# A change to a kernel

A Trainium2 kernel in Tile. Each change is traced through the code before it is run; then its result is given, and at the end why.

## The inputs

From the reference program:

~~~python
D_MODEL = 1024
BATCH = 1
SEQ = 256
DEPTH = 2
HEAD_DIM = 64
FOX_HEADS = 8
FOX_WIDTH = FOX_HEADS * HEAD_DIM
DIFF_HEADS = 4
DIFF_QK_WIDTH = DIFF_HEADS * 2 * HEAD_DIM
DIFF_V_DIM = 2 * HEAD_DIM
DIFF_V_WIDTH = DIFF_HEADS * DIFF_V_DIM
IN_SPLIT_SIZES = (FOX_WIDTH, FOX_WIDTH, FOX_WIDTH, FOX_HEADS, DIFF_QK_WIDTH, DIFF_QK_WIDTH, DIFF_V_WIDTH, D_MODEL, D_MODEL)
IN_SPLIT_POINTS = tuple(int(p) for p in np.cumsum(IN_SPLIT_SIZES)[:-1])
N_IN = int(sum(IN_SPLIT_SIZES))
FOX_V_OFFSET = 2 * FOX_WIDTH
DIFF_V_OFFSET = 3 * FOX_WIDTH + FOX_HEADS + 2 * DIFF_QK_WIDTH
BLOCK_Q = 128
REL_BUCKETS = 32
REL_MAX_DISTANCE = 128
FGATE_BIAS_INIT = 3.0
D_FF = 2816
N_EXPERTS = 8
TOP_K = 2
D_FF_EXPERT = 3584
LN_EPS = 1e-5
SUBLN_EPS = 1e-5
DEEPNORM_ALPHA = (2.0 * DEPTH) ** 0.25
DEEPNORM_BETA = (8.0 * DEPTH) ** -0.25
N_DENSE = (DEPTH + 1) // 2
N_MOE = DEPTH // 2
kernel_name = 'hybrid_fox_diffattn_deepnorm_moe'
~~~

The reference program's inputs, by name, type and shape:

~~~text
x: float32 [1, 256, 1024]
ln_in_g: float32 [1024]
ln_in_b: float32 [1024]
w_in: float32 [2, 1024, 5128]
b_fgate: float32 [2, 8]
lam_q1: float32 [2, 64]
lam_k1: float32 [2, 64]
lam_q2: float32 [2, 64]
lam_k2: float32 [2, 64]
subln_g: float32 [2, 128]
w_branch_fox: float32 [2, 512, 1024]
w_branch_diff: float32 [2, 512, 1024]
w_out: float32 [2, 1024, 1024]
ln_mix_g: float32 [2, 1024]
ln_mix_b: float32 [2, 1024]
rel_bias: float32 [32, 4]
w_ffn_gate_up: float32 [1, 1024, 5632]
w_ffn_down: float32 [1, 2816, 1024]
w_router: float32 [1, 1024, 8]
w_expert_gate_up: float32 [1, 8, 1024, 7168]
w_expert_down: float32 [1, 8, 3584, 1024]
ln_ffn_g: float32 [2, 1024]
ln_ffn_b: float32 [2, 1024]
~~~

## The kernel

This version passes the check below. Parts that the changes do not touch are left out, as marked.

~~~python
import math
from contextlib import ExitStack
import numpy as np
import concourse.bass as bass
from concourse import mybir
F32 = mybir.dt.float32
F32R = mybir.dt.float32r
BF = mybir.dt.bfloat16
I32 = mybir.dt.int32
AF = mybir.ActivationFunctionType
OP = mybir.AluOpType
AX = mybir.AxisListType.X
D = 1024
S = 256
DEPTH = 2
KT = D // 128
FOX = 512
D_FF = 2816
FK = D_FF // 128
NE = 8
FE = 3584
ALPHA = (2.0 * DEPTH) ** 0.25
EPS = 1e-5
BIG = -1e30
C_FQ, C_FK, C_FV, C_FG = 0, 512, 1024, 1536
C_DQ, C_DK, C_DV, C_GA, C_GB = 1544, 2056, 2568, 3080, 4104
PW = 2048
# ... lines 28 to 48 left out
class Body:
    def __init__(self, ctx, tc, a):
        self.tc, self.nc, self.a = tc, tc.nc, a
        self.const = ctx.enter_context(tc.tile_pool(name="const", bufs=1))
        self.wp = ctx.enter_context(tc.tile_pool(name="wp", bufs=3))
        self.keep = ctx.enter_context(tc.tile_pool(name="keep", bufs=2))
        self.dram = ctx.enter_context(tc.tile_pool(name="scr", bufs=1, space=bass.MemoryType.DRAM))
        self.nraw, self.nw = 4, 3
        self.extra, self.turn = None, 0
    def bank(self, tag, bufs):
        return self.ps.tile([128, 512], F32, name=tag, tag=tag, bufs=bufs)
    def side(self, ctx, name):
        return ctx.enter_context(self.tc.tile_pool(name=name, bufs=1, side="right", reuse_waits="tile"))
    def banks(self, ctx, name, **banks):
        self.nb = banks
        self.ps = ctx.enter_context(self.tc.tile_pool(name=name, bufs=1, space=bass.MemoryType.PSUM, reuse_waits="tile"))
    def mm_bank(self):
        return self.bank("mm", self.nb["mm"])
    def tp_bank(self):
        return self.bank("tp", self.nb["tp"])
    def aux_bank(self):
        return self.bank("aux", self.nb["aux"])
    def o_bank(self):
        return self.bank("o", self.nb["o"])
    def sm_bank(self):
        return self.bank("sm", self.nb["sm"])
    def mm(self, out, lhsT, rhs, start, stop):
        self.nc.tensor.matmul(out, lhsT, rhs, start=start, stop=stop)
    def gran(self, name, dt=F32):
        return self.wk.tile([128, 1024], dt, name=name, tag="g", bufs=self.ng)
    def hgran(self, name, dt=F32):
        return self.keep.tile([128, 1024], dt, name=name, tag="hT", bufs=4)
    def hrow(self, name, dt=F32):
        return self.keep.tile([128, D], dt, name=name, tag="h", bufs=4)
    def raw(self):
        pool, n = self.wp, self.nraw
        if self.extra:
            self.turn = (self.turn + 1) % (self.nraw + self.extra[1])
            if self.turn >= self.nraw:
                pool, n = self.extra
        return pool.tile([128, PW], F32, name="raw", tag="raw", bufs=n)
    def piece(self, src, behind=False):
        nc = self.nc
        A, B = src.shape[1], src.shape[2]
        n = A * B
        raw = self.raw()
        nc.sync.dma_start(raw[:, :n].rearrange("p (a b) -> p a b", b=B), src)
        hi = self.wp.tile([128, PW], F32R, name="whi", tag="whi", bufs=self.nw)
        lo = self.wp.tile([128, PW], F32R, name="wlo", tag="wlo", bufs=self.nw)
        with ExitStack() as ctx:
            if behind:
                for ins in self.hold:
                    ctx.enter_context(self.tc.issue_after(ins.ins))
            self.split(hi[:, :n], lo[:, :n], raw[:, :n])
        return (hi[:, :n].rearrange("p (a b) -> p a b", b=B),
                lo[:, :n].rearrange("p (a b) -> p a b", b=B))
    def tok(self, out, xT, k0, w, t, c0, c1, first, last):
        wh, wl = w
        n = wh.shape[1]
        xh, xl = xT
        for i in range(n):
            h = xh(k0 + i, t)
            self.mm(out, h, wh[:, i, c0:c1], first and i == 0, False)
            self.mm(out, h, wl[:, i, c0:c1], False, False)
            self.mm(out, xl(k0 + i, t), wh[:, i, c0:c1], False, last and i == n - 1)
    def feat(self, out, xT, k0, w, c0):
        wh, wl = w
        n = wh.shape[1]
        xh, xl = xT
        for i in range(n):
            h = xh(k0 + i, None)
            self.mm(out, wl[:, i, c0:c0 + 128], h, i == 0, False)
            self.mm(out, wh[:, i, c0:c0 + 128], h, False, False)
            self.mm(out, wh[:, i, c0:c0 + 128], xl(k0 + i, None), False, i == n - 1)
    def split(self, hi, lo, src):
        return (self.nc.scalar.activation(hi, src, AF.Copy),
                self.nc.vector.tensor_sub(lo, src, hi.bitcast(F32)))
    def wide(self, name, gran):
        t = {}
        for part in "hl":
            for half in range(2):
                t[part, half] = gran(name + part + str(half), F32R)
        def get(part):
            def f(kt, tt):
                g = t[part, kt // 4]
                c = (kt % 4) * 256
                if tt is None:
                    return g[:, c:c + 256]
                return g[:, c + tt * 128:c + tt * 128 + 128]
            return f
        return t, (get("h"), get("l"))
    def put_T(self, parts, src, tt):
        b = self.tp_bank()
        for i in range(4):
            self.nc.tensor.transpose(b[:, i * 128:(i + 1) * 128], src[:, i * 128:(i + 1) * 128], self.ident)
        cut = [p.rearrange("p (k s) -> p k s", s=256)[:, :, tt * 128:(tt + 1) * 128] for p in parts]
        return self.split(cut[0], cut[1], b.rearrange("p (k s) -> p k s", s=128))
    def rsqrt(self, v, n):
        nc = self.nc
        y, q, m = (self.keep.tile([128, 4], F32, name=f"rs_{i}", bufs=4)[:, :n] for i in "yqm")
        nc.vector.tensor_scalar(y.bitcast(I32), v.bitcast(I32), -0.5, float(0x5F3759DF), op0=OP.mult, op1=OP.add)
        nc.vector.tensor_scalar(m, v, -0.5, None, op0=OP.mult)
        for _ in range(3):
            if n == 1:
                nc.vector.scalar_tensor_tensor(q, y, m, y, op0=OP.mult, op1=OP.mult)
            else:
                nc.vector.tensor_mul(q, y, y)
                nc.vector.tensor_mul(q, q, m)
            nc.vector.scalar_tensor_tensor(y, q, 1.5, y, op0=OP.add, op1=OP.mult)
        return y
    def gb_load(self, g, b, tag):
        nc = self.nc
        out = []
        for ap in (g, b):
            halves = []
            for hf in range(2):
                x = self.wk.tile([128, 512], F32, name="ln_gb", tag=tag[0], bufs=tag[1])
                nc.sync.dma_start(x, bass.AP(tensor=ap.tensor, offset=ap.offset + hf * 512, ap=[[0, 128], [1, 512]]))
                halves.append(x)
            out.append(halves)
        return out
    def ln_tile(self):
        return self.keep.tile([128, 2, 6], F32, name="ln_st", bufs=4)
    def ln_stats(self, r, st, hf):
        self.nc.vector.bn_stats(out=st[:, hf], in_=r[:, hf * 512:(hf + 1) * 512])
    def ln_apply(self, r, st, gb, then):
        nc = self.nc
        mv = self.keep.tile([128, 2], F32, name="ln_mv")
        nc.vector.bn_aggr(out=mv, in_=st)
        ve = self.keep.tile([128, 1], F32, name="ln_ve")
        nc.vector.tensor_scalar(ve, mv[:, 1:2], EPS, None, op0=OP.add)
        rstd = self.rsqrt(ve, 1)
        for hf in range(2):
            cs = slice(hf * 512, hf * 512 + 512)
            nc.vector.scalar_tensor_tensor(r[:, cs], r[:, cs], mv[:, 0:1], gb[0][hf], op0=OP.subtract, op1=OP.mult)
            nc.vector.scalar_tensor_tensor(r[:, cs], r[:, cs], rstd, gb[1][hf], op0=OP.mult, op1=OP.add)
            last = then(hf)
        return last
    def setup(self):
        nc, a, c = self.nc, self.a, self.const
        pool = nc.gpsimd
        def pattern(name, shape, dt, base_val, cmp, fill, base, step, mult, tag=None):
            if tag:
                x = self.wk.tile([128, 512], dt, name=name, tag=tag, bufs=2)[:, :shape[1]]
            else:
                x = c.tile(shape, dt, name=name)
            pool.memset(x, base_val)
            pool.affine_select(out=x, in_=x, compare_op=cmp, fill=fill, base=base,
                               pattern=[[step, shape[1]]], channel_multiplier=mult)
            return x
# ... lines 199 to 203 left out
        self.identb = c.tile([128, 128], BF, name="identb")
        nc.vector.tensor_copy(self.identb, self.ident)
        self.fold = c.tile([128, 64], F32, name="fold")
        nc.vector.tensor_add(self.fold, self.ident[:, 0:64], self.ident[:, 64:128])
        self.antir = c.tile([128, 128], F32R, name="antir")
        nc.vector.tensor_copy(self.antir, anti)
        self.maskb = c.tile([128, 128], BF, name="maskb")
        nc.vector.tensor_copy(self.maskb, mask)
        self.belowb = c.tile([128, 128], BF, name="belowb")
        nc.vector.tensor_copy(self.belowb, below)
        self.onesb = c.tile([128, 128], BF, name="onesb")
        pool.memset(self.onesb, 1.0)
        self.iota = c.tile([128, 128], F32, name="iota")
        pool.iota(self.iota, pattern=[[1, 128]], base=0, channel_multiplier=0,
                  allow_small_or_imprecise_dtypes=True)
        self.iota2 = c.tile([128, 128], F32, name="iota2")
        pool.iota(self.iota2, pattern=[[0, 2], [1, 64]], base=0, channel_multiplier=0,
                  allow_small_or_imprecise_dtypes=True)
        self.tri8 = c.tile([128, 8, 8], F32, name="tri8")
        pool.memset(self.tri8, 1.0)
# ... lines 224 to 226 left out
        for t in range(2):
            x = c.tile([128, 128], F32, name=f"lx{t}")
            pool.memset(x, 0.0)
            self.lx.append(x)
        self.rows = c.tile([128, 30], F32, name="rows")
        nc.gpsimd.dma_start(self.rows, a["c_rows"])
    def setup_bias(self):
        nc, a, c = self.nc, self.a, self.const
        rel = self.at.tile([32, 4], F32, name="rel", bufs=1)
        nc.gpsimd.dma_start(rel, a["rel_bias"])
        hot = self.wk.tile([128, 512], F32, name="hot", tag="p", bufs=2)
        nc.gpsimd.dma_start(hot[:32, :384], a["c_band"][0:32])
        far = self.wk.tile([128, 512], F32, name="far", tag="p", bufs=2)
        nc.gpsimd.dma_start(far[:4, :384], a["c_band"][32:36])
        b = self.mm_bank()
        self.mm(b[:4, :384], rel, hot[:32, :384], True, True)
        band = self.at.tile([128, 512], F32, name="band", tag="pT", bufs=2)
        nc.vector.tensor_add(band[:4, :384], b[:4, :384], far[:4, :384])
        scr = self.dram.tile([4, 384], F32, name="scr")
        nc.gpsimd.dma_start(scr, band[:4, :384])
# ... lines 247 to 249 left out
        hi = self.at.tile([128, 4, 256], F32R, name="bias_h", bufs=1)
        lo = self.at.tile([128, 4, 256], F32R, name="bias_l", bufs=1)
        self.split(hi.rearrange("p h k -> p (h k)"), lo.rearrange("p h k -> p (h k)"), full)
        self.bias = (hi, lo)
    def mixer_small(self, l):
        nc, a = self.nc, self.a
        def bc(ap, n, name):
            x = self.at.tile([128, n], F32, name=name, bufs=1)
            nc.gpsimd.dma_start(x, bass.AP(tensor=ap.tensor, offset=ap.offset, ap=[[0, 128], [1, n]]))
            return x
# ... lines 260 to 263 left out
        s2 = self.at.tile([128, 2], F32, name="lam_s", bufs=1)
# ... lines 265 to 268 left out
        neg = self.at.tile([128, 1], F32, name="lam_n", bufs=1)
# ... lines 270 to 272 left out
    def forget(self, x):
        nc = self.nc
        def tmp(i):
            return self.at.tile([128, 2, 8], F32, name=f"fg{i}", bufs=1)
# ... lines 277 to 293 left out
        ch = self.wk.tile([128, 512], F32R, name="cum_h", tag="p2", bufs=2)[:, :256]
        cl = self.wk.tile([128, 512], F32, name="cum_l", tag="p2", bufs=2)[:, :256]
        self.split(ch, cl, cum[:, :256])
        r = self.rows
        L = self.at.tile([128, 256], F32R, name="cum_L", bufs=1)
        R = self.at.tile([128, 256], F32, name="cum_R", bufs=1)
# ... lines 300 to 304 left out
        RA = []
# ... lines 306 to 311 left out
    def softmax(self, b, n, w, tag):
        nc = self.nc
        b3 = b.rearrange("p (n w) -> p n w", w=w)
        m = self.at.tile([128, 4], F32, name="sm_m", bufs=4)
        nc.vector.tensor_reduce(m[:, :n], b3, axis=AX, op=OP.max, negate=True)
        p = self.wk.tile([128, 512], F32, name="p", tag=tag, bufs=2)
        s = self.at.tile([128, 4], F32, name="sm_s", bufs=4)
        for i in range(n):
            nc.scalar.activation(p[:, i * w:(i + 1) * w], b3[:, i], AF.Exp, bias=m[:, i:i + 1],
                                 accum_out=s[:, i:i + 1])
        return p, s
    def blocks_T(self, p):
        b = self.tp_bank()
        for i in range(4):
            self.nc.tensor.transpose(b[:, i * 128:(i + 1) * 128], p[:, i * 128:(i + 1) * 128], self.ident)
        pT = self.at.tile([128, 512], F32, name="pT", tag="pT", bufs=2)
        self.nc.scalar.activation(pT, b, AF.Copy)
        return pT
    def mixer(self, l, xT):
# ... lines 331 to 342 left out
        fg = self.at.tile([128, 2, 8], F32, name="fg", bufs=1)
        for t in range(2):
            v["f", t] = self.at.tile([128, 512], F32, name="fv", tag="v", bufs=4)
# ... lines 346 to 349 left out
        def proj(nm, c0, scale):
            qk[nm] = self.gran(nm)
            for i in range(2):
                wpc = self.piece(w[:, :, c0 + 256 * i:c0 + 256 * i + 256])
                b = self.mm_bank()
                for j in range(2):
                    self.feat(b[:, j * 256:(j + 1) * 256], xT, 0, wpc, j * 128)
                nc.scalar.activation(qk[nm][:, i * 512:(i + 1) * 512], b, AF.Copy, scale=scale)
                yield
            qk[nm] = qk[nm].rearrange("p (j s) -> p j s", s=256)
        def values():
            dps = {}
            for i in range(2):
                wpc = self.piece(w[:, 4 * i:4 * i + 4, C_DV:C_DV + 512])
                for t in range(2):
                    if i == 0:
                        dps[t] = self.mm_bank()
                    self.tok(dps[t], xT, 4 * i, wpc, t, 0, 512, i == 0, i == 1)
                yield
            for t in range(2):
                v["d", t] = self.at.tile([128, 512], F32, name="dv", tag="v", bufs=4)
                nc.scalar.activation(v["d", t], dps[t], AF.Copy)
        def beside(main, side, skip):
            for n, _ in enumerate(main):
                if n >= skip:
                    next(side, None)
            for _ in side:
                pass
        for part in (proj("fq", C_FQ, 0.125), proj("fk", C_FK, 1.0)):
            for _ in part:
                pass
        L, RA = self.forget(fg)
        yts = {}
        def y_tile():
            return self.at.tile([128, 512], F32, name="y", tag="y", bufs=2)
        def y_T(half):
            if half not in yts:
                yts[half] = [self.gran("yT", F32R) for _ in range(2)]
            return yts[half]
        def fox():
            for t in range(2):
                o = self.o_bank()
                si = self.at.tile([128, 8], F32, name="fsum", bufs=2)
# ... lines 393 to 422 left out
        def diff():
            for t in range(2):
                o = self.o_bank()
                kw = 128 * (t + 1)
                for g, n in ([(0, 4)] if t == 0 else [(0, 2), (2, 2)]):
                    pp = []
                    for c in range(2):
# ... lines 430 to 437 left out
                        r = self.at.tile([128, 4], F32, name="sm_r", bufs=4)
# ... lines 439 to 458 left out
                ss = self.at.tile([128, 4], F32, name="ss", bufs=2)
# ... lines 460 to 471 left out
        def gating(i):
            for nm, c0 in (("a", C_GA), ("b", C_GB)):
                wpc = self.piece(w[:, :, c0 + 256 * i:c0 + 256 * i + 256])
                b = self.mm_bank()
                for j in range(2):
                    self.feat(b[:, j * 256:(j + 1) * 256], xT, 0, wpc, j * 128)
                nc.scalar.activation(gate[nm, i // 2][:, (i % 2) * 512:(i % 2) * 512 + 512], b, AF.Tanh, scale=0.5)
                yield
        beside(fox(), (z for part in (proj("dk", C_DK, 1.0), proj("dq", C_DQ, 0.125), values()) for z in part), 0)
# ... lines 481 to 487 left out
        for i in range(2):
            wpc = [self.piece(wb[j][:, :, 512 * i:512 * i + 512]) for j in range(2)]
            for jp in range(2):
                parts = []
                for br in range(2):
# ... lines 493 to 495 left out
                    m = self.wk.tile([128, 512], F32, name="mrg", tag=("p", "p2")[br], bufs=2)
# ... lines 497 to 509 left out
        first = nk % 4
# ... lines 511 to 515 left out
        def load(i, hf):
            k0, n = cuts[i]
            pcs[i, hf] = self.piece(w[:, k0:k0 + n, hf * 512:hf * 512 + 512])
        def go(i, hf, t):
            if i == 0:
                ps[t, hf] = self.aux_bank() if hf else self.mm_bank()
            last = i == len(cuts) - 1
            self.tok(ps[t, hf], xT, cuts[i][0], pcs[i, hf], t, 0, 512, i == 0, last)
            if last:
                cs = slice(hf * 512, hf * 512 + 512)
                self.nc.vector.scalar_tensor_tensor(r[t][:, cs], h[t][:, cs], ALPHA, ps[t, hf], op0=OP.mult, op1=OP.add)
                self.ln_stats(r[t], st[t], hf)
        def norm(t):
            if t == 0:
                out.extend(self.wide("hT", self.hgran))
            return self.ln_apply(r[t], st[t], gb,
                                 lambda hf: self.put_T([out[0][p, hf] for p in "hl"], r[t][:, hf * 512:(hf + 1) * 512], t))
# ... lines 533 to 546 left out
    def ffn(self, xT):
# ... lines 548 to 550 left out
        for i in range(11):
# ... lines 552 to 557 left out
            if i == 0:
                pcs = [self.piece(w[:, :, c0:c0 + 256], c0 > 0) for c0 in (0, D_FF)]
                for t in range(2):
# ... lines 561 to 563 left out
                    s = self.wk.tile([128, 512], F32, name="silu", tag="p", bufs=2)
# ... lines 565 to 579 left out
            s = self.wk.tile([128, 512], F32, name="silu", tag="p", bufs=2)
# ... lines 581 to 583 left out
            self.split(hg["h", i // 2][:, cs], hg["l", i // 2][:, cs], s)
        def get(part):
            def f(kt, t):
                c = (kt % 4) * 256 + t * 128
                return hg[part, kt // 4][:, c:c + 128]
            return f
        return get("h"), get("l")
    def route(self, xT, h):
        nc, a = self.nc, self.a
        V = nc.vector
        def small(name, shape, dt=F32):
            return self.wk.tile(shape, dt, name=name, bufs=1)
# ... lines 596 to 602 left out
        sel = small("sel", [128, 16])
        selb = small("selb", [128, 16], BF)
        posm = small("posm", [128, 16])
        cnt = small("cnt", [128, 8])
        hot = [self.wk.tile([128, 9, 128], F32, name=f"hot{t}", bufs=1) for t in range(2)]
        x0 = [self.mm_bank() for _ in range(2)]
        for t in range(2):
            ts = slice(8 * t, 8 * t + 8)
            b = self.aux_bank()
            for kt in range(KT):
                cs = slice(kt * 8, kt * 8 + 8)
                xh, xl = xT[0](kt, t), xT[1](kt, t)
                self.mm(b[:8, :128], wl[:, cs], xh, kt == 0, False)
                self.mm(b[:8, :128], wh[:, cs], xh, False, False)
                self.mm(b[:8, :128], wh[:, cs], xl, False, kt == KT - 1)
            lgT = self.wk.tile([8, 128], F32, name="lgT", bufs=2)
            V.tensor_copy(lgT, b[:8, :128])
            tb = self.aux_bank()
            nc.tensor.transpose(tb[:, 0:8], lgT, self.ident[:8, :8])
            V.tensor_copy(lg[:, t], tb[:, 0:8])
            eq = self.wk.tile([128, 64], F32, name="rk_eq", bufs=2)
            gt = self.wk.tile([128, 64], F32, name="rk_gt", bufs=2)
# ... lines 625 to 630 left out
            rank = self.wk.tile([128, 8], F32, name="rank", bufs=2)
            V.tensor_reduce(rank, gt.rearrange("p (e j) -> p e j", j=8), axis=AX, op=OP.add)
            V.tensor_scalar(selb[:, ts], rank, 2.0, None, op0=OP.is_lt)
            V.tensor_scalar(sel[:, ts], rank, 2.0, None, op0=OP.is_lt)
            pb = self.aux_bank()
            self.mm(pb[:, 0:8], self.belowb, selb[:, ts], True, t == 0)
            if t == 1:
                self.mm(pb[:, 0:8], self.onesb, selb[:, 0:8], False, True)
            V.scalar_tensor_tensor(posm[:, ts], pb[:, 0:8], 1.0, sel[:, ts], op0=OP.add, op1=OP.mult)
            V.tensor_scalar(posm[:, ts], posm[:, ts], -1.0, None, op0=OP.add)
            V.tensor_scalar(hot[t][:, 0], self.iota, posm[:, 8 * t + 7:8 * t + 8], None, op0=OP.is_equal)
            for kt in range(KT):
                self.mm(x0[kt // 4][:, (kt % 4) * 128:(kt % 4) * 128 + 128], h[t][:, kt * 128:(kt + 1) * 128],
                        hot[t][:, 0], t == 0 and kt % 4 == 0, t == 1 and kt % 4 == 3)
        x = [self.hgran("x" + p, F32R) for p in "hl"]
        for q in range(2):
            self.split(x[0][:, q * 512:q * 512 + 512], x[1][:, q * 512:q * 512 + 512], x0[q])
        yield hot, [lambda kt, _, g=g: g[:, kt * 128:(kt + 1) * 128] for g in x]
        pb = self.aux_bank()
        self.mm(pb[:, 0:8], self.onesb, selb[:, 0:8], True, False)
        self.mm(pb[:, 0:8], self.onesb, selb[:, 8:16], False, True)
        V.tensor_copy(cnt, pb[:, 0:8])
        m = small("rt_m", [128, 2])
        V.tensor_reduce(m, lg, axis=AX, op=OP.max, negate=True)
        comb = small("comb", [128, 2, 8])
        for t in range(2):
            nc.scalar.activation(comb[:, t], lg[:, t], AF.Exp, bias=m[:, t:t + 1])
        V.tensor_mul(comb.rearrange("p t e -> p (t e)"), comb.rearrange("p t e -> p (t e)"), sel)
        s = small("rt_s", [128, 2])
        V.tensor_reduce(s, comb, axis=AX, op=OP.add)
        V.reciprocal(s, s)
        V.tensor_tensor(comb, comb, s[:, :, None].to_broadcast([128, 2, 8]), op=OP.mult)
        key = small("key", [128, 8])
        V.scalar_tensor_tensor(key, cnt, 8.0, self.rows[:, 14:22], op0=OP.mult, op1=OP.add)
        cmp = small("cmp", [128, 8, 8])
        V.tensor_tensor(cmp, key[:, None, :].to_broadcast([128, 8, 8]),
                        key[:, :, None].to_broadcast([128, 8, 8]), op=OP.is_gt)
        place = small("place", [128, 8])
        V.tensor_reduce(place, cmp, axis=AX, op=OP.add)
        at = small("at", [128, 8, 8])
        V.tensor_tensor(at, self.iota[:, 0:8, None].to_broadcast([128, 8, 8]),
                        place[:, None, :].to_broadcast([128, 8, 8]), op=OP.is_equal)
        def by_place(name, src):
            x = small("bp_t", [128, 8, 8])
            V.tensor_tensor(x, at, src[:, None, :].to_broadcast([128, 8, 8]), op=OP.mult)
            y = small(name, [128, 8])
            V.tensor_reduce(y, x, axis=AX, op=OP.add)
            return y
        eid = by_place("eid", self.iota[:, 0:8])
        eidi = small("eidi", [128, 8], I32)
        V.tensor_copy(eidi, eid)
        pos = [by_place(f"pos{t}", posm[:, 8 * t:8 * t + 8]) for t in range(2)]
        gates = [by_place(f"gate{t}", comb[:, t]) for t in range(2)]
        cnts = by_place("cnts", cnt)
        over = small("over", [128, 8])
        V.tensor_sub(over, cnts, self.rows[:, 22:30])
        overi = small("overi", [128, 8], I32)
        V.tensor_copy(overi, over)
        mx = small("omax", [128, 1])
        V.tensor_reduce(mx, over, axis=AX, op=OP.max)
        mxi = small("omaxi", [128, 1], I32)
        V.tensor_copy(mxi, mx)
        far = small("far", [128, 2])
        for t in range(2):
            V.tensor_scalar(far[:, t:t + 1], pos[t][:, 1:2], -128.0, None, op0=OP.add)
            for r in range(1, 5):
                V.tensor_scalar(hot[t][:, r], self.iota, pos[t][:, r:r + 1], None, op0=OP.is_equal)
            for r in range(5, 8):
                V.tensor_scalar(hot[t][:, r], self.iota2, pos[t][:, r:r + 1], None, op0=OP.is_equal)
            V.tensor_scalar(hot[t][:, 8], self.iota2, far[:, t:t + 1], None, op0=OP.is_equal)
        yield eidi, pos, gates, overi, mxi
    def gather(self, h, hot, idx, packed):
        w = 64 if packed else 128
        if packed:
            x = self.hgran("xp", F32R).rearrange("p (k s) -> p k s", s=128)
        else:
            x = [self.hgran("x" + p, F32R) for p in "hl"]
        for q in range(2):
            bk = self.aux_bank()
            for i in range(4):
                kt = 4 * q + i
                for t in range(2):
                    self.mm(bk[:, i * w:(i + 1) * w], h[t][:, kt * 128:(kt + 1) * 128], hot[t][:, idx, :w],
                            t == 0, t == 1)
            if packed:
                ks = slice(4 * q, 4 * q + 4)
                self.split(x[:, ks, 0:64], x[:, ks, 64:128], bk[:, :256].rearrange("p (k s) -> p k s", s=64))
            else:
                cs = slice(q * 512, q * 512 + 512)
                self.split(x[0][:, cs], x[1][:, cs], bk)
        if packed:
            return lambda kt: x[:, kt]
        return [lambda kt, _, g=g: g[:, kt * 128:(kt + 1) * 128] for g in x]
    def tile_mm(self, out, packed, x, k0, w, c0, first, last):
        if not packed:
            return self.tok(out, x, k0, w, 0, c0, c0 + 512, first, last)
        n = w[0].shape[1]
        for i in range(n):
            for j, part in enumerate(w):
                self.mm(out, x(k0 + i), part[:, i, c0:c0 + 512], first and i + j == 0, last and i == n - 1 and j == 1)
    def hidden(self, bks, packed, slots):
        nc = self.nc
        pool, tag, n_buf = slots
        if not packed:
            s = self.wk.tile([128, 512], F32, name="silu", tag="silu", bufs=4)
# ... lines 736 to 740 left out
            h = [pool.tile([128, 512], F32R, name="eh", tag=tag, bufs=n_buf) for _ in range(2)]
            self.split(h[0], h[1], tb)
            return h
        tb = self.tp_bank()
        for n, bk in enumerate(bks):
            s = self.wk.tile([128, 512], F32, name="rows", tag="silu", bufs=4)
            nc.scalar.activation(s, bk, AF.Copy)
            for i in range(4):
                self.mm(tb[:, 256 * n + i * 64:256 * n + (i + 1) * 64], s[:, i * 128:(i + 1) * 128], self.fold, True, True)
        s = self.wk.tile([128, 512], F32, name="silu", tag="silu", bufs=4)[:, :256]
        nc.scalar.activation(s, tb[:, :256], AF.Silu)
        nc.vector.tensor_mul(s, s, tb[:, 256:512])
        h = pool.tile([128, 512], F32R, name="eh", tag=tag, bufs=n_buf).rearrange("p (k s) -> p k s", s=128)
        self.split(h[:, :, 0:64], h[:, :, 64:128], s.rearrange("p (k s) -> p k s", s=64))
        return h
    def job(self, wg, wd, tiles, gates, place, hot, acc, banks):
        nc = self.nc
        hid = [[] for _ in tiles]
        dn = {}
        backs = []
        up_bank, dn_bank, out_bank = banks
        def up(c):
            bks = [[] for _ in tiles]
            for j, c0 in enumerate((512 * c, FE + 512 * c)):
                for i in range(2):
                    wpc = self.piece(wg(i, c0))
                    for n, (packed, x, _, _) in enumerate(tiles):
                        if i == 0:
                            bks[n].append(up_bank())
                        self.tile_mm(bks[n][-1], packed, x(), 4 * i, wpc, 0, i == 0, i == 1)
                    if i + j == 2:
                        for n, (packed, _, _, slots) in enumerate(tiles):
                            hid[n].append(self.hidden(bks[n], packed, slots))
                    yield 1
        def down(hf, i):
            wpc = self.piece(wd(hf, i))
            for n, (packed, _, _, _) in enumerate(tiles):
                hs = hid[n]
                if packed:
                    x = lambda kt: hs[kt // 4][:, kt % 4]
                else:
                    x = [lambda kt, _, p=p: hs[kt // 4][p][:, (kt % 4) * 128:(kt % 4) * 128 + 128] for p in range(2)]
                if i == 0:
                    dn[n] = dn_bank()
                self.tile_mm(dn[n], packed, x, 4 * i, wpc, 0, i == 0, i == 6)
            yield 1
        def end(hf):
            ys = []
            for n in range(len(tiles)):
                y = [self.wk.tile([128, 512], F32R, name="y", tag="y", bufs=self.ny) for _ in range(2)]
                self.split(y[0], y[1], dn[n])
                ys.append(y)
            last = 2 * len(tiles) - 1
            cs = slice(hf * 512, hf * 512 + 512)
            for t in range(2):
                bk = out_bank()
                k = 0
                for n in range(len(tiles)):
                    for part in ys[n]:
                        self.mm(bk, backs[n][:, t * 128:(t + 1) * 128], part, k == 0, k == last)
                        k += 1
                nc.vector.scalar_tensor_tensor(acc[t][:, cs], bk, gates()[t][:, place:place + 1], acc[t][:, cs],
                                               op0=OP.mult, op1=OP.add)
            yield 0
        def ups():
            for c in range(7):
                yield from up(c)
        def back():
            for n, (packed, _, idx, _) in enumerate(tiles):
                tb = self.tp_bank()
                for t in range(2):
                    nc.tensor.transpose(tb[:, t * 128:(t + 1) * 128], hot[t][:, idx], self.ident)
                x = self.wk.tile([128, 256], F32R, name="back", tag="back", bufs=3)
                nc.scalar.activation(x, tb[:, :256], AF.Copy)
                backs.append(x)
        def downs():
            for hf in range(2):
                for i in range(7):
                    yield from down(hf, i)
                    if hf == 0 and i == 2:
                        back()
                yield from end(hf)
        return ups(), downs()
    def moe(self, ctx, h, xT, g, b):
        nc, a, tc = self.nc, self.a, self.tc
        wg = a["w_expert_gate_up"][0]
        wd = a["w_expert_down"][0]
        def weights(e):
            if isinstance(e, int):
                sg, sd = wg[e], wd[e]
                sg = sg.rearrange("(k p) n -> p k n", p=128)
                sd = sd.rearrange("(k p) n -> p k n", p=128)
            else:
                sg = wg[bass.ds(e, 1)].rearrange("o (k p) n -> p (o k) n", p=128)
                sd = wd[bass.ds(e, 1)].rearrange("o (k p) n -> p (o k) n", p=128)
            return (lambda i, c0: sg[:, 4 * i:4 * i + 4, c0:c0 + 512]), (lambda hf, i: sd[:, 4 * i:4 * i + 4, hf * 512:hf * 512 + 512])
        def lazy(idx, packed, *slots):
            box = []
            def get():
                if not box:
                    box.append(self.gather(h, hot, idx, packed))
                return box[0]
            return packed, get, idx, slots
        ps1 = ExitStack()
        self.banks(ps1, "experts_ps", mm=4, tp=1, aux=3)
        one = self.mm_bank, self.aux_bank, self.mm_bank
        eh = self.wk, "eh", self.neh
        routing = self.route(xT, h)
        hot, x0 = next(routing)
        first = (False, lambda: x0, 0, eh)
        acc = []
        for t in range(2):
            y = self.hrow(f"acc{t}")
            nc.vector.tensor_scalar(y, h[t], ALPHA, None, op0=OP.mult)
            acc.append(y)
        late = {}
        up, down = self.job(*weights(NE - 1), [first], lambda: late["gates"], 0, hot, acc, one)
        for _ in range(4):
            next(up)
        eidi, pos, gates, overi, mxi = next(routing)
        late["gates"] = gates
        eid = {}
        def make(place, tiles, banks):
            eid[place] = nc.sync.value_load(eidi[0:1, place:place + 1], min_val=0, max_val=NE - 1)
            return self.job(*weights(eid[place]), tiles, lambda: gates, place, hot, acc, banks)
        def run(*steps):
            for part in steps:
                for _ in part:
                    pass
        def merge(x, y, nx, ny):
            i = j = 0
            more = [True, True]
            while any(more):
                k = 0 if more[0] and (not more[1] or i <= j) else 1
                n = next((x, y)[k], None)
                if n is None:
                    more[k] = False
                else:
                    i, j = i + (n / nx if k == 0 else 0), j + (n / ny if k == 1 else 0)
        for place in (2, 3, 4):
            run(up)
            tile = lazy(place, False, *eh)
            tile[1]()
            run(down)
            up, down = make(place, [tile], one)
        run(up)
        self.later.close()
        self.extra = None
        slots = self.side(self.later, "group")
        tiles = {1: [lazy(1, False, *eh), lazy(8, True, slots, "far", 7)]}
        for place in (5, 6, 7):
            tiles[place] = [lazy(place, True, slots, "near", 8)]
        for place in (1, 5):
            for x in tiles[place]:
                x[1]()
        run(down)
        ps1.close()
        self.banks(ctx, "group_ps", mm=4, sm=3, tp=1)
        self.aux_bank = self.sm_bank
        big = make(1, tiles[1], (self.mm_bank,) * 3)
        def small():
            for place in (5, 6, 7):
                up, down = make(place, tiles[place], (self.sm_bank,) * 3)
                yield from up
                for n, x in enumerate(down):
                    if n == 4 and place < 7:
                        tiles[place + 1][0][1]()
                    yield x
        merge((z for part in big for z in part), small(), 42, 126)
        self.overflow(h, hot, pos, gates, overi, mxi, weights, eid, acc)
        gb = self.gb_load(g, b, ("eh", self.neh))
        for t in range(2):
            st = self.ln_tile()
            for hf in range(2):
                self.ln_stats(acc[t], st, hf)
            def store(hf):
                cs = slice(hf * 512, hf * 512 + 512)
                nc.sync.dma_start(a["out"][t * 128:(t + 1) * 128, cs], acc[t][:, cs])
            self.ln_apply(acc[t], st, gb, store)
    def overflow(self, h, hots, pos, gates, overi, mxi, weights, eid, acc):
        nc, tc = self.nc, self.tc
        n = nc.values_load(mxi[0:1, 0:1], min_val=-S, max_val=S)
        with tc.If(n > 0):
            for place, base in ((0, 128), (1, 192), (2, 128), (3, 128), (5, 64), (6, 64), (7, 64)):
                more = nc.values_load(overi[0:1, place:place + 1], min_val=-S, max_val=S)
                with tc.If(more > 0):
                    self.rest(h, pos, gates, weights(NE - 1 if place == 0 else eid[place]), place, base, acc)
    def rest(self, h, pos, gates, w, place, base, acc):
        nc = self.nc
        wg, wd = w
        col = self.wk.tile([128, 2], F32, name="o_col", bufs=1)
        hot = []
        hb = self.tp_bank()
        for t in range(2):
            nc.vector.tensor_scalar(col[:, t:t + 1], pos[t][:, place:place + 1], -float(base), None, op0=OP.add)
            x = self.wk.tile([128, 512], F32, name="o_hot", tag="eh", bufs=self.neh)
            nc.vector.tensor_scalar(x[:, :128], self.iota, col[:, t:t + 1], None, op0=OP.is_equal)
            nc.tensor.transpose(hb[:, t * 128:(t + 1) * 128], x[:, :128], self.ident)
            hot.append(x)
        back = self.wk.tile([128, 256], F32, name="o_back", tag="back", bufs=3)
        nc.vector.tensor_copy(back, hb[:, :256])
        xT = self.hgran("o_xT")
        for q in range(2):
            bk = self.mm_bank()
            for i in range(4):
                kt = 4 * q + i
                for t in range(2):
                    self.mm(bk[:, i * 128:(i + 1) * 128], h[t][:, kt * 128:(kt + 1) * 128], hot[t][:, :128],
                            t == 0, t == 1)
            nc.scalar.activation(xT[:, q * 512:(q + 1) * 512], bk, AF.Copy)
        hT = []
        for c in range(7):
            bks = []
            for c0 in (512 * c, FE + 512 * c):
                bk = self.mm_bank()
                for i in range(2):
                    raw = self.raw()
                    w3 = raw[:, :2048].rearrange("p (a b) -> p a b", b=512)
                    nc.sync.dma_start(w3, wg(i, c0))
                    for k in range(4):
                        kt = 4 * i + k
                        self.mm(bk, xT[:, kt * 128:(kt + 1) * 128], w3[:, k], kt == 0, kt == KT - 1)
                bks.append(bk)
            s = self.wk.tile([128, 512], F32, name="silu", tag="silu", bufs=4)
# ... lines 965 to 969 left out
            x = self.wk.tile([128, 512], F32, name="o_h", tag="eh", bufs=self.neh)
            nc.scalar.activation(x, tb, AF.Copy)
            hT.append(x)
        for hf in range(2):
            dn = self.aux_bank()
            for i in range(7):
                raw = self.raw()
                w3 = raw[:, :2048].rearrange("p (a b) -> p a b", b=512)
                nc.sync.dma_start(w3, wd(hf, i))
                for k in range(4):
                    self.mm(dn, hT[i][:, k * 128:(k + 1) * 128], w3[:, k], i + k == 0, i == 6 and k == 3)
            cs = slice(hf * 512, hf * 512 + 512)
            y = self.wk.tile([128, 512], F32, name="o_y", tag="eh", bufs=self.neh)
            nc.scalar.activation(y, dn, AF.Copy)
            for t in range(2):
                bk = self.mm_bank()
                self.mm(bk, back[:, t * 128:(t + 1) * 128], y, True, True)
                nc.vector.scalar_tensor_tensor(acc[t][:, cs], bk, gates[t][:, place:place + 1], acc[t][:, cs],
                                               op0=OP.mult, op1=OP.add)
    def run(self, stop=None):
        with ExitStack() as early, ExitStack() as extra:
            with ExitStack() as ctx:
                self.ng = 11
                self.wk = ctx.enter_context(self.tc.tile_pool(name="dense", bufs=2))
                self.banks(ctx, "dense_ps", mm=3, tp=2, aux=2, o=1)
                self.at = self.side(early, "att")
                self.early, self.later = early, extra
                h, hT = self.dense(stop)
            if stop is not None:
                return h
            with ExitStack() as ctx:
                self.neh, self.ny = 14, 3
                self.wk = ctx.enter_context(self.tc.tile_pool(name="experts", bufs=2, reuse_waits="tile"))
                self.moe(ctx, h, hT, self.a["ln_ffn_g"][1], self.a["ln_ffn_b"][1])
    def dense(self, stop):
        nc, a = self.nc, self.a
        x = a["x"][0]
        xs = []
        for t in range(2):
            r = self.hrow("h")
            nc.sync.dma_start(r, x[t * 128:(t + 1) * 128, :])
            xs.append(r)
            if t == 0:
                gb = self.gb_load(a["ln_in_g"], a["ln_in_b"], ("gb", 4))
        self.setup()
        h = []
        tt, hT = self.wide("hT", self.hgran)
        for t in range(2):
            st = self.ln_tile()
            for hf in range(2):
                self.ln_stats(xs[t], st, hf)
            last = self.ln_apply(xs[t], st, gb, lambda hf: self.put_T([tt[p, hf] for p in "hl"], xs[t][:, hf * 512:(hf + 1) * 512], t))
            h.append(xs[t])
            if t == 0:
                self.hold = last
        self.setup_bias()
        for l in range(DEPTH):
            mT, wo = self.mixer(l, hT)
            h, hT = self.out_norm(h, mT, wo, KT, a["ln_mix_g"][l], a["ln_mix_b"][l])
            if stop == ("mix", l):
                return h, hT
            if l == 0:
                fT = self.ffn(hT)
                wd = a["w_ffn_down"][0].rearrange("(k p) n -> p k n", p=128)
                h, hT = self.out_norm(h, fT, wd, FK, a["ln_ffn_g"][l], a["ln_ffn_b"][l])
                if stop == ("ffn", l):
                    return h, hT
        return h, hT
_INS = ["x", "ln_in_g", "ln_in_b", "w_in", "b_fgate", "lam_q1", "lam_k1", "lam_q2", "lam_k2", "subln_g",
# ... lines 1039 to 1041 left out
def kernel(**inputs):
    import concourse.bacc as _bacc
    import concourse.tile as _tile
    from concourse.bass_utils import run_bass_kernel_spmd as _run
    nc = _bacc.Bacc("TRN2", target_bir_lowering=False, num_devices=1)
    arrays, aps = {}, {}
    band, rows = constants()
    for name, arr in [(n, np.ascontiguousarray(inputs[n])) for n in _INS] + [("c_band", band), ("c_rows", rows)]:
        arrays["in_" + name] = arr
        aps[name] = nc.dram_tensor("in_" + name, arr.shape, mybir.dt.from_np(arr.dtype), kind="ExternalInput").ap()
    aps["out"] = nc.dram_tensor("out", (S, D), F32, kind="ExternalOutput").ap()
    with _tile.TileContext(nc, schedule_with_timeline_sim=True) as tc:
        with ExitStack() as ctx:
            Body(ctx, tc, aps).run()
    r = _run(nc, [arrays], core_ids=[0])
    return r.results[0]["out"].reshape(1, S, D)
~~~

## The check

Each version is built for the chip and then run in the instruction-level simulator with its race detector on. The run must end, and the outputs must be finite and agree with the reference within bounds. A version can fail by a data race, a semaphore race, a deadlock, NaN or inf, wrong values, a read of memory that it has not written, or a refusal by the build. The simulator fills memory that was never written with NaN and refuses most reads of bytes that still belong to an earlier tile. Tile gives a tile its slot at its first write; tiles of one tag take their slots in the order in which the code first writes them, while other ready work may be reordered; a deadlock over slots is found when the kernel is built. The race detector takes semaphore waits and drains, with what follows from them, as order. Queue order serves between TensorE's matmuls and transposes, except in the row-tile case below; on another engine it does not order a compute instruction's write after an earlier compute instruction's read, whatever the distance. It also counts as data races, when nothing orders them, two engines on one PSUM bank and 32-partition quadrant, reads included; two matmuls from different row tiles of one tiling mode into one bank and quadrant; and two Pool instructions in which different Q7 cores both read or both write the same 16 partitions, the cores being counted from each operand's start partition. A wait on an engine's compute instruction covers its earlier compute instructions. Most reads of SBUF or PSUM bytes last written under another tensor's name are refused, padding included.

## Change 1, to the kernel above

~~~diff
--- before.py
+++ after.py
@@ -70,8 +70,6 @@
         return self.bank("aux", self.nb["aux"])
     def o_bank(self):
         return self.bank("o", self.nb["o"])
-    def sm_bank(self):
-        return self.bank("sm", self.nb["sm"])
     def mm(self, out, lhsT, rhs, start, stop):
         self.nc.tensor.matmul(out, lhsT, rhs, start=start, stop=stop)
     def gran(self, name, dt=F32):
@@ -781,14 +779,14 @@
                 else:
                     x = [lambda kt, _, p=p: hs[kt // 4][p][:, (kt % 4) * 128:(kt % 4) * 128 + 128] for p in range(2)]
                 if i == 0:
-                    dn[n] = dn_bank()
-                self.tile_mm(dn[n], packed, x, 4 * i, wpc, 0, i == 0, i == 6)
+                    dn[hf, n] = dn_bank()
+                self.tile_mm(dn[hf, n], packed, x, 4 * i, wpc, 0, i == 0, i == 6)
             yield 1
         def end(hf):
             ys = []
             for n in range(len(tiles)):
                 y = [self.wk.tile([128, 512], F32R, name="y", tag="y", bufs=self.ny) for _ in range(2)]
-                self.split(y[0], y[1], dn[n])
+                self.split(y[0], y[1], dn[hf, n])
                 ys.append(y)
             last = 2 * len(tiles) - 1
             cs = slice(hf * 512, hf * 512 + 512)
@@ -801,7 +799,6 @@
                         k += 1
                 nc.vector.scalar_tensor_tensor(acc[t][:, cs], bk, gates()[t][:, place:place + 1], acc[t][:, cs],
                                                op0=OP.mult, op1=OP.add)
-            yield 0
         def ups():
             for c in range(7):
                 yield from up(c)
@@ -819,8 +816,9 @@
                     yield from down(hf, i)
                     if hf == 0 and i == 2:
                         back()
-                yield from end(hf)
-        return ups(), downs()
+                    if hf == 1 and i == 1:
+                        end(0)
+        return ups(), downs(), lambda: end(1)
     def moe(self, ctx, h, xT, g, b):
         nc, a, tc = self.nc, self.a, self.tc
         wg = a["w_expert_gate_up"][0]
@@ -841,72 +839,75 @@
                     box.append(self.gather(h, hot, idx, packed))
                 return box[0]
             return packed, get, idx, slots
-        ps1 = ExitStack()
-        self.banks(ps1, "experts_ps", mm=4, tp=1, aux=3)
-        one = self.mm_bank, self.aux_bank, self.mm_bank
+        self.banks(ctx, "experts_ps", mm=4, tp=1, aux=3)
         eh = self.wk, "eh", self.neh
         routing = self.route(xT, h)
         hot, x0 = next(routing)
-        first = (False, lambda: x0, 0, eh)
         acc = []
         for t in range(2):
             y = self.hrow(f"acc{t}")
             nc.vector.tensor_scalar(y, h[t], ALPHA, None, op0=OP.mult)
             acc.append(y)
-        late = {}
-        up, down = self.job(*weights(NE - 1), [first], lambda: late["gates"], 0, hot, acc, one)
-        for _ in range(4):
-            next(up)
+        got = {}
+        eid = {0: NE - 1}
+        tiles = {0: [(False, lambda: x0, 0, eh)]}
+        for place in (2, 3, 4):
+            tiles[place] = [lazy(place, False, *eh)]
+        def chain(places, banks):
+            end = None
+            for k, place in enumerate(places):
+                if place:
+                    eid[place] = nc.sync.value_load(got["eidi"][0:1, place:place + 1], min_val=0, max_val=NE - 1)
+                up, down, next_end = self.job(*weights(eid[place]), tiles[place], lambda: got["gates"], place, hot, acc, banks)
+                for n, z in enumerate(up):
+                    if n == 1 and end:
+                        end()
+                    yield z
+                for n, z in enumerate(down):
+                    if n == 4 and k + 1 < len(places):
+                        tiles[places[k + 1]][0][1]()
+                    yield z
+                end = next_end
+            yield end
+        def run(steps, n=None):
+            for z in steps:
+                if callable(z):
+                    return z
+                if n is not None:
+                    n -= 1
+                    if n == 0:
+                        return
+        def merge(x, y, nx, ny, lead):
+            i = j = 0
+            while i < nx or j < ny:
+                if i < nx and i * (ny - lead) <= j * nx:
+                    i += 1
+                    yield next(x)
+                else:
+                    j += 1
+                    yield next(y)
+        one = chain((0, 2, 3, 4), (self.mm_bank, self.aux_bank, self.mm_bank))
+        run(one, 4)
         eidi, pos, gates, overi, mxi = next(routing)
-        late["gates"] = gates
-        eid = {}
-        def make(place, tiles, banks):
-            eid[place] = nc.sync.value_load(eidi[0:1, place:place + 1], min_val=0, max_val=NE - 1)
-            return self.job(*weights(eid[place]), tiles, lambda: gates, place, hot, acc, banks)
-        def run(*steps):
-            for part in steps:
-                for _ in part:
-                    pass
-        def merge(x, y, nx, ny):
-            i = j = 0
-            more = [True, True]
-            while any(more):
-                k = 0 if more[0] and (not more[1] or i <= j) else 1
-                n = next((x, y)[k], None)
-                if n is None:
-                    more[k] = False
-                else:
-                    i, j = i + (n / nx if k == 0 else 0), j + (n / ny if k == 1 else 0)
-        for place in (2, 3, 4):
-            run(up)
-            tile = lazy(place, False, *eh)
-            tile[1]()
-            run(down)
-            up, down = make(place, [tile], one)
-        run(up)
+        got["gates"], got["eidi"] = gates, eidi
+        run(one, 4 * 42 - 4 - 6)
         self.later.close()
         self.extra = None
         slots = self.side(self.later, "group")
-        tiles = {1: [lazy(1, False, *eh), lazy(8, True, slots, "far", 7)]}
+        tiles[1] = [lazy(1, False, *eh), lazy(8, True, slots, "far", 7)]
         for place in (5, 6, 7):
             tiles[place] = [lazy(place, True, slots, "near", 8)]
         for place in (1, 5):
             for x in tiles[place]:
                 x[1]()
-        run(down)
-        ps1.close()
-        self.banks(ctx, "group_ps", mm=4, sm=3, tp=1)
-        self.aux_bank = self.sm_bank
-        big = make(1, tiles[1], (self.mm_bank,) * 3)
-        def small():
-            for place in (5, 6, 7):
-                up, down = make(place, tiles[place], (self.sm_bank,) * 3)
-                yield from up
-                for n, x in enumerate(down):
-                    if n == 4 and place < 7:
-                        tiles[place + 1][0][1]()
-                    yield x
-        merge((z for part in big for z in part), small(), 42, 126)
+        last = run(one)
+        big = chain((1,), (self.mm_bank,) * 3)
+        small = chain((5, 6, 7), (self.aux_bank,) * 3)
+        for n, z in enumerate(merge(big, small, 43, 127, 8)):
+            if n == 1:
+                last()
+            if callable(z):
+                z()
         self.overflow(h, hot, pos, gates, overi, mxi, weights, eid, acc)
         gb = self.gb_load(g, b, ("eh", self.neh))
         for t in range(2):
~~~

### Trace

1. The diff, hunk by hunk.
 - `sm_bank` is deleted.
 - In `job`, the down accumulators become `dn[hf, n]`, and `end` reads `dn[hf, n]`.
 - `end` loses `yield 0` and becomes a plain function.
 - `downs` calls `end(0)` after `down(1, 1)`; the second end is returned as `lambda: end(1)`.
 - In `moe`, one PSUM pool `mm=4, tp=1, aux=3` replaces `experts_ps` and `group_ps`.
 - `make` and the old loops become `chain`, a new `run(steps, n)` and a new `merge` with fixed counts 43, 127 and a lead of 8.
 - Gathers move to trip 4 of the preceding job's downs; `later.close()` moves to six yields before the end of place 4.
 - The tail uses `big` on `(self.mm_bank,) * 3` and `small` on `(self.aux_bank,) * 3`. `self.ny` stays 3 and `self.neh` stays 14.

2. `sm_bank`: its users were `self.aux_bank = self.sm_bank` and the old `small`; both are gone. `rest` calls `self.aux_bank()`, which resolves to tag "aux" in the live pool. The bank total is 4 + 1 + 3 = 8, equal to the eight 2 KiB banks per partition.

3. Yield counts. `ups` gives 7 × 4 = 28 and `downs` gives 2 × 7 = 14, so 42 per job.
 - `chain` over four places gives 168 plus the final `yield end`. `run(one, 4)` stops after four, and `run(one, 158)` stops at 162, which is place 4's down index 7 (hf = 1, i = 0).
 - `merge` takes 43 = 42 + 1 and 127 = 126 + 1, which include each chain's `end`. It ends with no `next` on an exhausted generator.

4. Python names. `got["gates"]` and `got["eidi"]` are set right after `next(routing)`. Their first readers are `end(0)` of place 0 and the `value_load` of place 2, both past yield 4, so both are set in time. `tiles[1]` is filled before `big` is first advanced.

5. Place 0, 2, 3 and 4 jobs, one tile each, banks `(mm, aux, mm)`. At `hf = 1, i = 1`, aux holds dn[0,0] and dn[1,0], two of three. `end(0)` takes two mm banks, with nothing of `up` live there. The gather at down trip 4 takes aux one at a time beside dn[0,0]. The late `end(1)` runs after the second yield of the next `up`: one mm bank for gate, then two out banks, three of four. Two "y" tiles are needed with three slots. No wait closes on itself.

6. Gathers for places 1 and 5 after yield 162. Place 4's dn[0,0] and dn[1,0] hold two aux banks; each gather bank is split and released, so the third suffices. Tag "hT" with four slots takes 2 + 1 + 1 for lazy(1), far and near. Place 4's own gathered pair was last read by its `up`, which is finished. This closes.

7. `last()` at merge trip 1: `big` has written at most two mm banks (one per tile for gate), and the two out banks bring it to four. dn is on aux, and only two "y" tiles are used. This closes too.

8. `big`, place 1: two tiles, all banks from tag "mm" with four slots. During `up`, `bks` takes 2 tiles × 2 = 4 mm banks, released by `hidden`, whose unpacked body is partly left out. The down phase:
 - hf = 0, i = 0: dn[0,0] and dn[0,1] take two mm slots.
 - hf = 0, i = 6: both are complete, but no `end(0)` follows here.
 - hf = 1, i = 0: dn[1,0] and dn[1,1] take the other two. All four mm slots are live.
 - hf = 1, i = 1: more accumulation, then `end(0)`.

9. Question: can `end(0)` proceed with four mm slots live and `ny` = 3? The y tiles, in code order, are Y0, Y1 (`self.split(y[0], y[1], dn[hf, n])` for n = 0), then Y2, Y3 for n = 1. With three "y" slots, Y3 needs a slot back, and the first to leave among these is one of Y0, Y1, Y2.
 - Y0 and Y1 are written from dn[0,0]; dn[0,0] is then released.
 - Y2 is written by the activation from dn[0,1].
 - Y3 is written by `tensor_sub(lo, src, ...)`, which also reads dn[0,1]; so dn[0,1] stays live until Y3 has been written.

10. The out banks: `bk = out_bank()` for t = 0 takes dn[0,0]'s slot. Its matmuls with Y0, Y1 and Y2 can run; the one with Y3 cannot. The t = 1 bank needs another mm slot. The possible sources:
 - dn[0,1]: released only after Y3 is written.
 - bk of t = 0: released only after its `scalar_tensor_tensor`, which follows the matmul with Y3.
 - dn[1,0] and dn[1,1]: released by the splits in `end(1)`, into y tiles that come later in tag "y" than Y3.

 Y3 needs Y0, Y1 or Y2 released. Each is read by both t passes through `for part in ys[n]: self.mm(bk, ...)`, so each still awaits a matmul into the t = 1 bank. The cycle is: t = 1 bank → dn[0,1] release → Y3 write → Y0 release → t = 1 matmul → t = 1 bank.

11. Does reordering break the cycle? dn[1,0] and dn[1,1] are first written in code order before the out banks of the same tag, so the out banks cannot overtake them. Moving the t = 1 matmul on Y0 ahead of the t = 0 matmul on Y3 does not help, because the missing item is the bank. The `small` chain's y tiles share the three slots and can only take slots away; its banks are aux and cannot stand in for mm.

12. Resolving against the passing version: its `end(0)` came right after `down(0, 6)`, with only dn[0] and dn[1] live. Two mm slots were free, so both out banks were obtainable at once. The t = 1 matmul on Y0 could run, Y0 left, and Y3 got its slot. Four y tiles over three slots worked only because two banks were free. Delaying `end(0)` past the first write of dn[1,*] removes those two banks.

13. Other places: `end(1)` of `big` has dn[1,0] and dn[1,1] live and two free mm slots, as before. `small` at hf = 1, i = 1 has dn[0,0], dn[1,0] and one out bank on aux; the second out bank comes from dn[0,0] once its two y tiles are written. "back" needs 2 for `big` plus 1 for `small`, within three slots. None of these adds a fault.

14. Weighing: the cycle in steps 9 to 11 rests on printed lines and on counts (mm = 4, ny = 3, two tiles), and it holds on every schedule that keeps tag order. It appears while slots are assigned, before any value is computed. No race or unwritten read was found ahead of it. The forecast is a deadlock over slots, found at the build.

Verdict before the run: it deadlocks (chance of passing: 4 in 100).

### Result

The version deadlocked.

~~~text
DeadlockException: Deadlock detected!
Tile y_13048 (needed by I-13050, InstTensorTensor from kernel.py::123) is waiting for a slot of tag 'y' (without tag= or offset=, a tile's tag is its name) of pool 'experts' (bufs=3); all of that tag's slots are held by y_13043, y_13044, y_13047.
Tile mm_13057 (needed by I-13058, InstMatmult from kernel.py::74) is waiting for a slot of tag 'mm' (without tag= or offset=, a tile's tag is its name) of pool 'experts_ps' (bufs=4); all of that tag's slots are held by mm_12345, mm_12889, mm_12902, mm_13051.
If the tiles on a line above must be live at the same time, raise bufs= for their tag or give some of them another tag.
  line 1054, in kernel: with _tile.TileContext(nc, schedule_with_timeline_sim=True) as tc:
~~~

## Trying a fix

Steps 9 and 10 found this fault. `y_13048` is Y3, behind Y0, Y1 and Y2 (`y_13043`, `y_13044`, `y_13047`). `mm_13057` is the t = 1 bank, behind `mm_12345` (dn[0,1]), `mm_12889` and `mm_12902` (dn[1,0], dn[1,1]) and `mm_13051` (t = 0).

~~~diff
--- before.py
+++ after.py
@@ -817,5 +817,5 @@
                     if hf == 0 and i == 2:
                         back()
-                    if hf == 1 and i == 1:
+                    if (hf, i) == ((1, 1) if len(tiles) == 1 else (0, 6)):
                         end(0)
         return ups(), downs(), lambda: end(1)
~~~

For the two-tile job, `end(0)` now precedes the first write of dn[1,0] and dn[1,1], so two "mm" slots serve both out banks and Y0 can leave for Y3. One-tile jobs keep the delay. No pool grows and no yield moves, so 43 and 127 still hold. The remaining risk is a fault that the deadlock hid, in the shared aux banks, the earlier gathers or left-out lines; the printed counts show none. Chance of passing: 86 in 100.

The patched version passed the check.

The run confirms that the patched version builds and passes the check in the simulator; it was not run on a chip. The patch cures the fault for the check and adds no order beyond the passing kernel's. It gives up one part of the change: the two-tile job of place 1 no longer delays `end(0)`. The one-tile jobs keep the delay.

## Why change 1 failed

The rule comes from the message: a tile waits while all its tag's slots are held. Four y tiles pass through three slots only if both out banks can be had before the fourth is written, since each y tile is read for t = 0 and t = 1. Before the change, `yield from end(hf)` right after `down(0, 6)` protected these lines: two mm banks were free then.

On a chip. The build stops while the instructions are being ordered, so no program exists and nothing reaches a chip.

The trace in hindsight. The forecast was right. Steps 8 to 11 decided it, and they hold: four mm banks live against four y tiles on three slots, with the waits that the message lists. Step 12 asks for more than is needed when it says that the old place worked only because two banks were free: dn[0,0]'s slot comes back once Y0 and Y1 are written, so one free bank beside it would have served both out banks.

Recounted: 28 + 14 = 42 yields per job; 4 + 158 = 162, which is place 4's down index 7.

The result settles step 11's question whether reordering could escape. Step 8 leans on the partly printed `hidden` for the release of `bks`, which the verdict does not need. The patched version moves only the two-tile job's `end(0)`, back to where step 12 places it. It passed with `self.ny` still 3, which bears out that steps 5 to 7 and 13 close on three "y" slots.

To carry over. When a change delays a consumer past the first write of the next accumulators, recount the slots of every tag it uses at the new place, for the job with the most tiles. Tiles that outnumber their slots may have depended on banks that were free at the old place.
